# A change to a kernel

A Trainium2 kernel in raw Bass. Each change is traced through the code before it is run; then its result is given, and at the end why.

## The inputs

From the reference program:

~~~python
D_MODEL = 1024
BATCH = 1
SEQ = 256
DEPTH = 2
DEC_BATCH = 8
DEC_SEQ = 1
PAST_LEN = 2048
PAGE_SIZE = 128
S5_GROUP = 16
S5_STATE = 64
S5_WIDTH = D_MODEL
S5_GROUPS = S5_WIDTH // S5_GROUP
SSD_WIDTH = D_MODEL
SSD_HEAD_DIM = 64
SSD_HEADS = SSD_WIDTH // SSD_HEAD_DIM
SSD_GROUPS = 4
SSD_HEADS_PER_GROUP = SSD_HEADS // SSD_GROUPS
SSD_STATE = 128
SSD_CONV = 4
SSD_CONV_DIM = SSD_WIDTH + 2 * SSD_GROUPS * SSD_STATE
RET_HEADS = 4
RET_QK_DIM = 128
RET_V_DIM = 256
RET_QK_WIDTH = RET_HEADS * RET_QK_DIM
RET_WIDTH = RET_HEADS * RET_V_DIM
ROPE_BASE = 10000.0
N_BRANCH = 3
D_FF = 4 * D_MODEL
CHUNK = 128
EPS = 1e-6
IN_SIZES = (S5_WIDTH, SSD_WIDTH, SSD_CONV_DIM, SSD_HEADS, RET_QK_WIDTH, RET_QK_WIDTH, RET_WIDTH, RET_WIDTH, N_BRANCH * D_MODEL)
N_IN = sum(IN_SIZES)
kernel_name = "hybrid_s5_ssd_retention_gated_decoder_step"
F32 = jnp.float32
~~~

The reference program's inputs, by name, type and shape:

~~~text
x_prompt: float32 [1, 256, 1024]
x_sample: float32 [8, 1, 1024]
state_s5_re: float32 [2, 8, 64, 64]
state_s5_im: float32 [2, 8, 64, 64]
state_ssd: float32 [2, 8, 16, 64, 128]
state_conv: float32 [2, 8, 3, 2048]
state_ret: float32 [2, 8, 4, 256, 128]
norm1_w: float32 [2, 1024]
w_in: float32 [2, 1024, 10256]
s5_a_re: float32 [2, 64, 64]
s5_a_im: float32 [2, 64, 64]
s5_log_dt: float32 [2, 64]
s5_b_re: float32 [2, 64, 64, 16]
s5_b_im: float32 [2, 64, 64, 16]
s5_c_re: float32 [2, 64, 16, 64]
s5_c_im: float32 [2, 64, 16, 64]
s5_d: float32 [2, 1024]
w_s5_out: float32 [2, 1024, 2048]
ssd_conv_w: float32 [2, 4, 2048]
ssd_conv_b: float32 [2, 2048]
ssd_dt_bias: float32 [2, 16]
ssd_a_log: float32 [2, 16]
ssd_d: float32 [2, 16]
ssd_norm_w: float32 [2, 1024]
w_ssd_out: float32 [2, 1024, 1024]
w_ret_out: float32 [2, 1024, 1024]
w_out: float32 [2, 1024, 1024]
norm2_w: float32 [2, 1024]
w_mlp_up: float32 [2, 1024, 4096]
w_mlp_down: float32 [2, 4096, 1024]
final_norm_w: float32 [1024]
~~~

## The kernel

This version passes the check below. Parts that the changes do not touch are left out, as marked.

~~~python
import math
from contextlib import ExitStack
import numpy as np
import concourse.bass as bass
from concourse import mybir
F32 = mybir.dt.float32
ALU = mybir.AluOpType
ACT = mybir.ActivationFunctionType
P = 128
D_MODEL = 1024
SEQ = 256
DEPTH = 2
SAMPLES = 8
PAST_LEN = 2048
TOK = SEQ + SAMPLES
NB = D_MODEL // P
D_FF = 4096
S5_GROUPS, S5_STATE, S5_CH = 64, 64, 16
PAIRS = S5_GROUPS // 2
LIFT = 4
CHUNKS = SEQ // LIFT
HEADS, HEAD_DIM, SSD_G, SSD_N = 16, 64, 4, 128
CONV_DIM = 2048
CB = CONV_DIM // P
TAPS = 4
XC_W = TAPS - 1 + SEQ + SAMPLES * TAPS
CONV_OUT = XC_W - (TAPS - 1)
# ... lines 28 to 32 left out
SCORE_W = SEQ + P
RING = 4
TWO_PI = 2.0 * math.pi
C_IDENT, C_ONES, C_MASK = 0, 128, 256
# ... lines 37 to 43 left out
CONST_W = C_WEND + 2 * RET_H
# ... lines 45 to 75 left out
O_CONST = 0
O_PRM = O_CONST + CONST_W
PRM_W = 600
O_H = O_PRM + PRM_W
O_XN = O_H + NB * TOK
# ... lines 81 to 84 left out
O_G = O_Z + NB * TOK
O_QK = O_G + NB * TOK
O_V = O_QK + NB * TOK
O_XC = O_V + NB * TOK
O_R = O_XC + CB * XC_W
# ... lines 90 to 97 left out
O_DTS = O_R
O_VTOK = O_DTS + 8 * TOK
O_VW = O_VTOK + NB * TOK
O_BTOK = O_VW + 2048
O_SC = O_BTOK + 1024
# ... lines 103 to 105 left out
O_TMP = O_DEC + 3072
O_STOUT = O_TMP + 2048
O_ZG = O_STOUT + 1024
O_M = O_ZG + NB * TOK
SB_W = max(O_SM + 2048, O_M + NB * TOK)
# ... lines 111 to 123 left out
def mixer_fills(lyr):
    s5_inputs = ["cre0", "cre1", "cim0", "cim1", "h0", "cs"] + [f"G{i}" for i in range(16)]
    head = ["prm", "s5p", "n1"] + s5_inputs if lyr == 0 else ["prm", "s5p"] + s5_inputs + ["n1"]
# ... lines 127 to 143 stand in the diff
                 ("s5b", 0): 5, ("s5b", 2): 6, ("s5b", 3): 7}
FILL = {}
_bank, _count = 0, [0, 0, 0, 0]
for _l in range(DEPTH):
    for _n in mixer_fills(_l):
        _bank = 0 if _n in ("Y00", "Y10") else (_bank + 1) % 4
        _count[_bank] += 1
# ... lines 151 to 162 stand in the diff
    {**{("x0", 2 + k): [k] for k in range(6)}, **{("x1", b): [6 + b] for b in range(8)}, ("qk", 0): [14], ("qk", 1): [15]},
]
JOIN_AFTER = [5, 13]
def build_trunk(nc, t):
    ctx = ExitStack()
    with ctx:
        arena = ctx.enter_context(nc.sbuf_tensor("arena", [P, SB_W], F32))
        small = ctx.enter_context(nc.sbuf_tensor("small", [P, 192], F32))
# ... lines 171 to 175 left out
        def sem(name):
            return ctx.enter_context(nc.semaphore(name))
        def view(off, *dims, p0=0, p1=P):
            n = int(np.prod(dims))
            ap = arena[p0:p1, off:off + n]
            names = "abcd"[:len(dims)]
            if len(dims) > 1:
                ap = ap.rearrange(f"p ({' '.join(names)}) -> p {' '.join(names)}",
                                  **{k: d for k, d in zip(names, dims)})
            return ap
        ident = view(O_CONST + C_IDENT, P)
# ... lines 187 to 200 left out
        xn = view(O_XN, NB, TOK)
# ... lines 202 to 206 left out
        qk = view(O_QK, NB, TOK)
        v = view(O_V, NB, TOK)
        hid = view(O_HID, 32, TOK)
        xc = view(O_XC, CB, XC_W)
# ... lines 211 to 228 left out
        bank_filled = [sem(f"bank_filled{i}") for i in range(4)]
        bank_drained = [sem(f"bank_drained{i}") for i in range(4)]
# ... lines 231 to 236 stand in the diff
            def __init__(self, eng, semaphore):
                self.eng, self.sem, self.n = eng, semaphore, 0
            def step(self, ins):
                ins.then_inc(self.sem, 1)
# ... lines 241 to 246 left out
        def fills_of(lyr):
            def bank(name):
                return banks[4 + FILL[lyr, name][0]]
            def filled(eng, name):
                eng.wait_ge(bank_filled[FILL[lyr, name][0]], FILL[lyr, name][1])
            def drained(eng, name):
                eng.wait_ge(bank_drained[FILL[lyr, name][0]], FILL[lyr, name][1])
            def is_drained(ins, name):
                ins.then_inc(bank_drained[FILL[lyr, name][0]], 1)
# ... lines 256 to 283 left out
        vtok, vw = view(O_VTOK, 2, D_MODEL), view(O_VW, 2, D_MODEL)
        btok = view(O_BTOK, 2, 512)
        sc = view(O_SC, 2, SCORE_W)
        seg, ex = view(O_SEG, 2, SCORE_W), view(O_EXP, 2, SCORE_W)
# ... lines 288 to 293 stand in the diff
        head_rms = view(O_SEG, 4, TOK)
        vs, ys = view(O_PRM + PR_VS, NB, SAMPLES), small[:, 0:64].rearrange("p (a b) -> p a b", a=NB)
# ... lines 296 to 298 left out
        with nc.Block() as block:
# ... lines 300 to 361 left out
            def _(pe):
# ... lines 363 to 382 left out
                def prep(lyr):
                    s = of_layer[lyr]
                    bank, filled, drained, _ = fills_of(lyr)
                    def open_fill(name):
                        b, f = FILL[lyr, name]
                        if f > 1:
                            pe.wait_ge(bank_drained[b], f - 1)
                        return banks[4 + b]
                    def close_fill(ins, name):
                        ins.then_inc(bank_filled[FILL[lyr, name][0]], 1)
# ... lines 393 to 430 left out
                def mixer(lyr, with_prep):
                    s = of_layer[lyr]
                    bank, filled, drained, _ = fills_of(lyr)
                    _, s5_vectors, c_and_states, s5_input_matrices = prep(lyr)
                    def open_fill(name):
                        b, f = FILL[lyr, name]
                        if f > 1:
                            pe.wait_ge(bank_drained[b], f - 1)
                        return banks[4 + b]
                    def close_fill(ins, name):
                        ins.then_inc(bank_filled[FILL[lyr, name][0]], 1)
                    def unit(name, rhs, ready=None, before=None):
                        n = LOADS_PER_LAYER * lyr + UNITS.index(name)
                        for b in range(8):
                            c = b // 2
                            if before:
                                before(b)
                            if b % 2 == 0:
                                pe.wait_ge(w_landed[c], n * 16 + 16)
                            bank_free(lyr, name, b)
                            for k in range(8):
                                if ready and b == 0:
                                    pe.wait_ge(s[ready], k + 1)
                                mm = pe.matmul(banks[b % 4][:, 0:TOK], ring[:, c, k, (b % 2) * P:(b % 2) * P + P],
                                               rhs[:, k, :], start=(k == 0), stop=(k == 7))
                            mm.then_inc(proj_filled, 1)
# ... lines 457 to 510 left out
                    def s5_outputs(hf):
                        if hf == 0:
                            pe.wait_ge(s["scan_done"], 2)
                        for i in range(4):
# ... lines 515 to 526 left out
                            close_fill(mm, nm)
                    def in_g(b):
                        if b == 0:
                            s5_toeplitz(0)
                        elif b == 4:
# ... lines 532 to 548 stand in the diff
                        for j in range(4):
                            mm = pe.transpose(o[:, j * P:(j + 1) * P],
                                              sv[:, 73 + 2 * j:75 + 2 * j, :].rearrange("p a b -> p (a b)"), ident)
                        close_fill(mm, "nss")
                        o = open_fill("nsp")
                        close_fill(pe.transpose(o[0:64, 0:P], sv[:, 72, :], ident), "nsp")
                        pe.wait_ge(s["dtw_in"], 16)
                        o = open_fill("dt")
# ... lines 557 to 562 stand in the diff
                        elif b == 5:
                            s5_outputs(1)
                    unit("z", xn, before=in_z)
# ... lines 566 to 579 left out
                    def ret_outputs(hh):
# ... lines 581 to 584 left out
                        for ph in range(2):
                            vcol = (2 * hh + ph) * P
# ... lines 587 to 604 left out
                    def end_states(name, half, left, right):
# ... lines 606 to 610 left out
                        close_fill(mm, name)
                    drained(pe, "rk1")
# ... lines 613 to 629 stand in the diff
                    pe.wait_ge(tables_in, 16)
                    o = open_fill("sc")
                    for i, r in enumerate((DT_AC, DT_DELTA, DT_DW)):
# ... lines 633 to 673 left out
                    def in_reto(m):
                        if m > 0:
                            head_outputs(m - 1)
                        if m % 2 and m < 7:
                            gg = (m + 1) // 2
# ... lines 679 to 689 stand in the diff
                    drained(pe, "sb1")
                    for half in range(2):
                        end_states(f"sst{half}", half, lambda tb, b: vw[:, tb, b * P:(b + 1) * P],
                                   lambda tb, b: btok[:, tb, (b // 2) * P:(b // 2 + 1) * P])
                    return unit, mean_square
                def mlp(lyr, unit, mean_square, prep_next):
                    s = of_layer[lyr]
                    def in_up(j):
                        def at_block(b):
                            if (j, b) == (0, 2):
                                mean_square("n2", sq_n2, 2)
                            if prep_next:
                                vectors, s5_vectors, c_and_states, s5_input_matrices = prep_next
                                if (j, b) == (0, 4):
                                    vectors()
                                elif (j, b) == (0, 7):
                                    s5_vectors()
                                elif (j, b) == (2, 5):
                                    c_and_states()
                                elif (j, b) == (2, 7):
                                    s5_input_matrices(0)
                                elif (j, b) == (3, 5):
                                    s5_input_matrices(1)
# ... lines 713 to 756 left out
                for lyr in range(DEPTH):
                    more = lyr + 1 < DEPTH
                    unit, mean_square = mixer(lyr, lyr == 0)
# ... lines 760 to 762 left out
            def _(act):
                def copy(out, in_, scale=1.0):
                    return nc.scalar.activation(out, in_, ACT.Copy, scale=scale)
# ... lines 766 to 775 left out
                def prep(lyr):
                    s = of_layer[lyr]
                    bank, filled, drained, is_drained = fills_of(lyr)
# ... lines 779 to 826 left out
                    def keep_c_and_states():
                        for ri, nm in enumerate(("cre", "cim")):
                            for i in range(2):
                                filled(act, f"{nm}{i}")
                                src = bank(f"{nm}{i}").rearrange("p (m g c) -> p m g c", g=2, c=16)
# ... lines 832 to 840 left out
                def root_mean(lyr, out, name, width):
                    bank, filled, drained, is_drained = fills_of(lyr)
                    filled(act, name)
                    is_drained(nc.scalar.activation(out, bank(name)[:, 0:TOK], ACT.Sqrt, scale=1.0 / width, bias=eps), name)
                def mixer(lyr, with_prep):
                    s = of_layer[lyr]
                    bank, filled, drained, is_drained = fills_of(lyr)
# ... lines 848 to 901 left out
                    def keep_toeplitz(hf):
                        filled(act, f"K{hf}")
                        for j in range(4):
                            src = bank(f"K{hf}")[32 * j:32 * j + 32, :].rearrange("p (i c) -> p i c", i=4)
                            for r in range(LIFT):
                                ins = copy(toep[32 * r:32 * r + 32, j:16:4, 32 * r:P], src[:, :, 0:P - 32 * r])
                        is_drained(ins, f"K{hf}")
                    def keep_outputs(hf):
# ... lines 910 to 913 left out
                        for mm in range(4):
                            rows = slice(32 * mm, 32 * mm + 32)
# ... lines 916 to 923 left out
                    def in_g(b):
                        if b == 0:
                            act.wait_ge(s["conv_silu"], PER_LAYER["conv_silu"] * lyr + 16)
                            keep_toeplitz(0)
                        elif b == 4:
                            keep_outputs(0)
                    drain_unit(lyr, "g", g_block, before=in_g)
                    def load_state(n):
# ... lines 932 to 951 stand in the diff
                        return v[:, blk, SEQ + b:SEQ + b + 1]
                    def keep_s5_states():
                        filled(act, "nss")
                        is_drained(copy(news.rearrange("p a b -> p (a b)"), bank("nss")[:, :]), "nss")
                        filled(act, "nsp")
                        is_drained(copy(newp, bank("nsp")[0:64, 0:P]), "nsp")
                    def store_s5_states():
                        drained(act, "nss")
# ... lines 960 to 970 left out
                    def in_z(b):
                        if b == 0:
                            act.wait_ge(s["newst_ready"], 1)
                            filled(act, "K1")
                        elif b == 2:
                            keep_toeplitz(1)
                        elif b == 5:
                            keep_outputs(1)
# ... lines 979 to 984 stand in the diff
                    for k in range(NB):
                        act.wait_ge(s["gelu_arg"], PER_LAYER["gelu_arg"] * lyr + k + 1)
                        tanh(u[:, k, :], u[:, k, :], math.sqrt(2.0 / math.pi)).then_inc(s["gelu_tanh"], 1)
                    for hh in range(4):
                        filled(act, f"ry{hh}")
# ... lines 990 to 995 stand in the diff
                    nc.scalar.activation(dts[:, DT_E, :], dts[:, DT_E, :], ACT.Exp, scale=-1.0).then_inc(s["dt_exp"], 1)
                    def store_states(pfx, dst):
                        for half in range(2):
                            filled(act, f"{pfx}{half}")
                            is_drained(copy(stout[:, 4 * half:4 * half + 4, :],
                                            bank(f"{pfx}{half}")[:, :].rearrange("p (a b) -> p a b", a=4)), f"{pfx}{half}")
                        for half in range(2):
                            drained(act, f"{pfx}{half}")
# ... lines 1004 to 1007 left out
                    def ret_sample(unit_name, b):
                        if (unit_name, b) in RET_SAMPLE_AT:
                            outer_products(RET_SAMPLE_AT[unit_name, b], ret_v)
                    drain_unit(lyr, "s5a", lambda b, ps: copy(zr[:, b, :], ps, 0.25), before=lambda b: ret_sample("s5a", b))
                    act.wait_ge(s["z_silu"], PER_LAYER["z_silu"] * lyr + 8)
                    def in_s5b(b):
                        ret_sample("s5b", b)
                        if b == 3:
                            act.wait_ge(s["acum_ready"], 1)
                            nc.scalar.activation(dts[:, DT_DW, 0:SEQ], dts[:, DT_AC, 0:SEQ], ACT.Exp, scale=-1.0,
                                                 bias=dts[:, DT_AC, SEQ - 1:SEQ]).then_inc(s["wend_exp"], 1)
                            nc.scalar.activation(dts[:, DT_RHS, 8:16], dts[:, DT_LA, SEQ:TOK], ACT.Exp).then_inc(s["dt_rows"], 1)
                        if b == 4:
                            store_state(7)
                            act.wait_ge(s["ret_yc"], 1)
                        if b >= 4:
                            for k in (2 * b - 8, 2 * b - 7):
# ... lines 1025 to 1031 stand in the diff
                            for hh in range(4):
                                root_mean(lyr, head_rms[:, hh, :], f"rn{hh}", RET_P)
                    drain_unit(lyr, "gate0", gate0_block, before=in_gate0)
                    filled(act, "sc")
                    is_drained(copy(cols, bank("sc")[:, 0:232]), "sc")
                    for tb in range(2):
                        filled(act, f"sb{tb}")
                        is_drained(copy(btok[:, tb, :], bank(f"sb{tb}")[:, :]), f"sb{tb}")
                    def exponentials(m):
# ... lines 1041 to 1043 left out
                        for h2 in range(2):
                            nc.scalar.activation(ex[:, h2, :], seg[:, h2, :], ACT.Exp).then_inc(s["exp_ready"], 1)
                    def ssd_v(blk, b):
                        return vs[:, blk, b:b + 1]
                    def in_reto(b):
                        exponentials(b)
                        if b % 2:
# ... lines 1051 to 1057 stand in the diff
                    store_state(15)
# ... lines 1059 to 1072 stand in the diff
                    for k in range(NB):
                        unit_drained(act, lyr, "wo", k + 1)
                        copy(xn[:, k, :], h[:, k, :], prm[:, PR_N2 + k:PR_N2 + k + 1]).then_inc(s["xw2_ready"], 1)
                        nc.scalar.activation(sq_n2[:, k, :], h[:, k, :], ACT.Square).then_inc(s["squares2"], 1)
                    act.wait_ge(s["st_out"], 16)
# ... lines 1078 to 1168 left out
            def _(dve):
                V = nc.vector
                def add_square(chain, squares, squares_sem, k, last_sem):
# ... lines 1172 to 1174 left out
                    ins = V.tensor_tensor(squares[:, 0, :], squares[:, 0, :], squares[:, k, :], ALU.add)
# ... lines 1176 to 1181 left out
                def prep(lyr, chain):
                    s = of_layer[lyr]
                    bank, filled, drained, is_drained = fills_of(lyr)
# ... lines 1185 to 1297 left out
                def mixer(lyr, chain, first):
                    s = of_layer[lyr]
                    bank, filled, drained, is_drained = fills_of(lyr)
# ... lines 1301 to 1325 left out
                    for mm in range(4):
                        src = u[32 * mm:32 * mm + 32, :, :]
# ... lines 1328 to 1330 left out
                        ins = V.tensor_copy(u4[96:128, mm:PAIRS:4, 72:80], src[:, :, SEQ:TOK])
# ... lines 1332 to 1339 left out
                    def conv_silu(k):
# ... lines 1341 to 1352 left out
                        V.tensor_tensor(qk[:, k, :], qk[:, k, :], zr[:, k, :], ALU.add).then_inc(s["rope_done"], 1)
# ... lines 1354 to 1361 left out
                    for k in range(CB):
# ... lines 1363 to 1367 left out
                        for tap in range(1, TAPS):
                            wt = w0 + CB * tap
                            ins = V.scalar_tensor_tensor(y, xc[:, k, tap:tap + CONV_OUT], prm[:, wt:wt + 1], y,
# ... lines 1371 to 1382 left out
                    def output_matrices(hf):
# ... lines 1384 to 1399 left out
                        for g2 in range(2):
                            hv, cc = slice(64 * g2, 64 * g2 + 64), slice(16 * g2, 16 * g2 + 16)
                            for ri in range(2):
                                ins = V.tensor_copy(bblk[hv, ri, :, cc], bb[hv, ri, lo:hi, :])
                                if g2 + ri < 2:
                                    chain.step(ins)
                        ins.then_inc(s["e_ready"], 1)
                    for nm in ("cre0", "cre1", "cim0", "cim1"):
                        drained(dve, nm)
                    dve.wait_ge(s["wide_zero"], PER_LAYER["wide_zero"] * (lyr + 1))
                    output_matrices(0)
# ... lines 1411 to 1418 stand in the diff
                        dve.wait_ge(s["scan_done"], part + 1)
                    def silu_g(k):
                        unit_drained(dve, lyr, "g", k + 1)
                        V.scalar_tensor_tensor(g[:, k, :], zr[:, k, :], 1.0, g[:, k, :], ALU.add, ALU.mult)\
                            .then_inc(s["g_silu"], 1)
# ... lines 1424 to 1426 left out
                    output_matrices(1)
# ... lines 1428 to 1448 stand in the diff
                        drained(dve, f"Y{k // 4}{k % 4}")
                        chain.link(V.scalar_tensor_tensor(zr[:, k, :], u[:, k, :], prm[:, PR_D + k:PR_D + k + 1], zr[:, k, :],
                                                          ALU.mult, ALU.add))
                        chain.link(V.scalar_tensor_tensor(u[:, k, :], zr[:, k, :], 0.044715, zr[:, k, :], ALU.mult, ALU.mult))
                        V.scalar_tensor_tensor(u[:, k, :], u[:, k, :], 1.0, zr[:, k, :], ALU.add, ALU.mult)\
                            .then_inc(s["gelu_arg"], 1)
# ... lines 1455 to 1462 left out
                    V.tensor_tensor(E_, X, S_, ALU.max).then_inc(s["dt_abs"], 1)
# ... lines 1464 to 1494 left out
                    V.tensor_tensor_scan(AC[:, 0:SEQ], ones[0:HEADS, 0:1].to_broadcast([HEADS, SEQ]), LA[:, 0:SEQ], 0.0,
                                         ALU.mult, ALU.add).then_inc(s["acum_ready"], 1)
                    V.tensor_copy(RH[:, 0:8], DL[:, SEQ:TOK]).then_inc(s["dt_rows"], 1)
                    V.tensor_copy(RH[:, 16:17], c16[0:HEADS, 2:3]).then_inc(s["dt_rows"], 1)
                    for k in range(NB):
                        unit_drained(dve, lyr, "z", k + 1)
                        V.scalar_tensor_tensor(zg[:, k, :], m_[:, k, :], 1.0, zg[:, k, :], ALU.add, ALU.mult)\
# ... lines 1502 to 1508 stand in the diff
                    for k in range(NB):
                        unit_drained(dve, lyr, "s5b", k + 1)
                        V.scalar_tensor_tensor(m_[:, k, :], m_[:, k, :], 1.0, zr[:, k, :], ALU.add, ALU.mult)\
                            .then_inc(s["gates_m"], 1)
                    for hh in range(4):
                        inverse_root(f"rn{hh}", head_rms[:, hh, :], head_rms[:, hh, :])
                        for k in (2 * hh, 2 * hh + 1):
                            chain.step(V.tensor_tensor(v[:, k, :], v[:, k, :], head_rms[:, hh, :], ALU.mult))
# ... lines 1517 to 1523 stand in the diff
                            .then_inc(s["gates_m"], 1)
                    drained(dve, "sc")
                    per_block = cols[:, 96:232].rearrange("p (k n) -> p k n", k=NB)
                    chain.step(V.tensor_tensor(vs, xc[:, 0:NB, SEQ:TOK], per_block[:, :, 0:8], ALU.mult))
                    for i in range(4):
                        filled(dve, f"sv{i}")
                        tb, half = i // 2, i % 2
                        src = bank(f"sv{i}")[:, :].rearrange("p (a b) -> p a b", a=8)
# ... lines 1532 to 1547 left out
                    def log_decays(m):
# ... lines 1549 to 1551 left out
                        for h2 in range(2):
                            hd = 2 * m + h2
                            src = bank(f"sa{m}")[:, h2 * SEQ:(h2 + 1) * SEQ]
                            V.tensor_scalar(seg[:, h2, 0:SEQ], src, cols[:, hd:hd + 1], 0.0, ALU.subtract, ALU.min)
                            ins = V.tensor_scalar(seg[:, h2, SEQ:SCORE_W], src[:, P:SEQ], cols[:, 16 + hd:17 + hd], 0.0,
# ... lines 1557 to 1562 left out
                    for m in range(8):
# ... lines 1564 to 1568 left out
                        is_drained(V.scalar_tensor_tensor(xc[:, m, 0:SEQ], xc[:, m, 0:SEQ], per_block[:, m, 16:17],
                                                          bank(f"sy{m}")[:, 0:SEQ], ALU.mult, ALU.add), f"sy{m}")
                        if m % 2:
                            advance(8 + m // 2, ssd_decay)
                    for b in range(4, 8):
# ... lines 1574 to 1580 stand in the diff
                    chain.link(V.tensor_tensor(xc[:, 0:NB, SEQ:TOK], vs, ys, ALU.add))
                    for k in range(NB):
                        V.tensor_tensor(xc[:, k, 0:TOK], xc[:, k, 0:TOK], zg[:, k, :], ALU.mult).then_inc(s["ssd_yz"], 1)
                    for k in range(NB):
                        unit_drained(dve, lyr, "gate2", k + 1)
                        chain.link(V.scalar_tensor_tensor(u[:, k, :], zr[:, k, :], 1.0, u[:, k, :], ALU.add, ALU.mult))
                        V.tensor_tensor(m_[:, k, :], m_[:, k, :], u[:, k, :], ALU.add).then_inc(s["gates_m"], 1)
# ... lines 1588 to 1595 left out
                        V.tensor_tensor(m_[:, k, :], m_[:, k, :], u[:, k, :], ALU.add).then_inc(s["merged"], 1)
# ... lines 1597 to 1655 left out
                bank, filled, drained, is_drained = fills_of(0)
# ... lines 1657 to 1681 left out
            def _(pool):
                G = nc.gpsimd
                chain = Chain(pool, pool_step)
                def layer(lyr):
                    s = of_layer[lyr]
                    bank, filled, drained, is_drained = fills_of(lyr)
                    pool.wait_ge(proj_filled, block_at(lyr, "u") + 8)
                    pool.wait_ge(s["xn_ready"], NB)
                    G.memset(u4[:, :, 0:8], 0.0).then_inc(s["pool_zero"], 1)
                    G.memset(u4[:, :, 72:80], 0.0).then_inc(s["pool_zero"], 1)
                    G.memset(sv[:, 8, :], 0.0).then_inc(s["pool_zero"], 1)
                    G.memset(xc[:, :, 0:TAPS - 1], 0.0).then_inc(s["pool_zero"], 1)
                    pool.wait_ge(s["pairs_joined"], 1)
# ... lines 1695 to 1710 stand in the diff
                    fac = lambda ap: ap.rearrange("p (i m) -> p i m", i=2)[:, None, :, :].to_broadcast([P, SAMPLES, 2, PAIRS])
                    chain.link(G.tensor_tensor(prod, h0, fac(a1r), ALU.mult))
                    chain.link(G.tensor_tensor(add, add, prod, ALU.add))
                    chain.link(G.tensor_tensor(prod[:, :, ::-1, :], h0, fac(a1i), ALU.mult))
                    G.tensor_tensor(add, add, prod, ALU.add).then_inc(s["newst_ready"], 1)
                    def add_pairs(squared):
                        for hh in range(4):
# ... lines 1718 to 1730 stand in the diff
_INS = ["x_prompt", "x_sample", "state_s5_re", "state_s5_im", "state_ssd", "state_conv", "state_ret", "norm1_w", "w_in",
        "s5_a_re", "s5_a_im", "s5_log_dt", "s5_b_re", "s5_b_im", "s5_c_re", "s5_c_im", "s5_d", "w_s5_out",
        "ssd_conv_w", "ssd_conv_b", "ssd_dt_bias", "ssd_a_log", "ssd_d", "ssd_norm_w", "w_ssd_out", "w_ret_out",
        "w_out", "norm2_w", "w_mlp_up", "w_mlp_down", "final_norm_w"]
_OUTS = [("y_prompt", (1, SEQ, D_MODEL)), ("y_sample", (SAMPLES, 1, D_MODEL))]
# ... lines 1736 to 1756 left out
~~~

## The check

Each version is built for the chip and then run in the instruction-level simulator with its race detector on. The run must end, and the outputs must be finite and agree with the reference within bounds. A version can fail by a data race, a semaphore race, a deadlock, NaN or inf, wrong values, a read of memory that it has not written, or a refusal by the build. The simulator fills memory that was never written with NaN and refuses most reads of bytes that still belong to an earlier tile.

## Change 1, to the kernel above

~~~diff
--- before.py
+++ after.py
@@ -127,17 +127,16 @@
     return (
         head + [f"V{i}" for i in range(16)] + [f"tail{i}" for i in range(4)]
         + [f for hf in range(2) for f in ([f"K{hf}"] + [f"Y{hf}{i}" for i in range(4)])]
-        + ["nss", "nsp", "dt"]
+        + ["nss", "nsp", "dt", "rows"]
         + [f"rv{i}" for i in range(4)]
         + ["rs0", "rs1", "rk0", "rk1", "ry0", "rs2", "ry1", "rs3", "ry2", "ry3", "rst0", "rst1"]
-        + [f for b in range(8) for f in (f"rkb{b}", f"rqb{b}")] + [f"rn{h}" for h in range(4)]
+        + [f"rn{h}" for h in range(4)]
         + ["sc"] + [f"sv{i}" for i in range(4)] + ["sb0", "sb1"]
         + ["ss0", "sa0"]
         + [f for m in range(8) for f in (([f"sy{m - 1}"] if m else [])
                                          + ([f"ss{(m + 1) // 2}"] if m % 2 and m < 7 else [])
-                                         + ([f"sa{m + 1}"] if m < 7 else [])
-                                         + ([f"skb{m // 2}", f"sqb{m // 2}"] if m % 2 else []))] + ["sy7"]
-        + [f for b in range(4, 8) for f in (f"skb{b}", f"sqb{b}")] + [f"sn{h}" for h in range(4)]
+                                         + ([f"sa{m + 1}"] if m < 7 else []))] + ["sy7"]
+        + [f"sn{h}" for h in range(4)]
         + ["sst0", "sst1", "n2"]
     )
 RET_SAMPLE_AT = {("s5a", 0): 0, ("s5a", 1): 1, ("s5a", 3): 2, ("s5a", 5): 3, ("s5a", 7): 4,
@@ -151,12 +150,14 @@
         FILL[_l, _n] = (_bank, _count[_bank])
 PR_N1, PR_N2, PR_D, PR_SN, PR_CB, PR_CW, PR_FN, PR_ROWS = 0, 8, 16, 24, 32, 48, 112, 120
 PR_DTW, PR_C16, PR_COLS, PR_VS = 120, 248, 256, 488
-PER_LAYER = dict(conv_y=16, conv_t=16, conv_silu=16, gelu_arg=8, gelu_tanh=8, rope_done=8, g_silu=8, z_silu=8, exp_ready=16, exp_masked=16, wide_zero=8)
+PER_LAYER = dict(gates_m=24, ssd_yz=8, scan_step=96, pair_sums=8,
+                 conv_y=16, conv_t=16, conv_silu=16, gelu_arg=8, gelu_tanh=8, rope_done=8, g_silu=8, z_silu=8, exp_ready=16, exp_masked=16, wide_zero=8,
+                 outer_ready=16, advanced=16, rows_out=16, picked=2, rows_in=32, spread=16)
 SEMS = """square_sum vec_in s5_in b_in c_in h0_in convst_in head_in dtw_in raw_ready squares xn_ready prm_ready
     s5a_cols trig_arg trig_ready pool_zero u4_ready bd_ready tails_out pairs_joined scan_done newst_ready
-    s5st_out e_ready gelu_done st_out pair_sums dec_in0 dec_in1 dec_in2 dec_out0 dec_out1 dec_out2 ret_yc
-    retsq ret_norm gates_m dt_abs dt_exp alog_exp acum_ready wend_exp dt_rows ssd_yz ssdsq ssd_norm
-    merged hid_ready scan_step xw2_ready squares2 fin_raw chunk_used""".split()
+    s5st_out e_ready gelu_done st_out dec_in0 dec_in1 dec_in2 dec_out0 dec_out1 dec_out2 ret_yc
+    retsq ret_norm dt_abs dt_exp alog_exp acum_ready wend_exp dt_rows ssdsq ssd_norm
+    merged hid_ready xw2_ready squares2 fin_raw chunk_used""".split()
 CONV_TANH_AT = [
     {**{("x1", 5 + i): [2 * i, 2 * i + 1] for i in range(3)}, **{("qk", b): [6 + b] for b in range(8)},
      ("v", 0): [14], ("v", 1): [15]},
@@ -231,6 +232,7 @@
         counted = {n: sem(n) for n in PER_LAYER}
         of_layer = [{**counted, **{n: sem(f"{n}_{i}") for n in SEMS}} for i in range(DEPTH)]
         dve_step, act_step, pool_step = sem("dve_step"), sem("act_step"), sem("pool_step")
+        scratch = nc.dram_tensor("sample_rows", (DEPTH, 2, SAMPLES, NB, P), F32).ap()
         def unit_drained(eng, lyr, name, n):
             eng.wait_ge(dve_drained if name in DVE_UNITS else act_drained, drained_at(lyr, name) + n)
         class Chain:
@@ -288,6 +290,10 @@
         dec = view(O_DEC, 3, NB, P)
         outer = view(O_TMP, 2, NB, P)
         stout = view(O_STOUT, NB, P)
+        rows = view(O_STOUT + 640, 2, P, p1=64)
+        picked = [small[:, 0:64], view(O_PRM + PR_VS, 64)]
+        rows4 = [arena[0:P:32, o:o + 2 * NB * P] for o in (O_SC, O_QK)]
+        kq = [view(O_VW, 2, NB, P), view(O_DTS, 2, NB, P)]
         zg = view(O_ZG, NB, TOK)
         m_ = view(O_M, NB, TOK)
         sq8 = view(O_VTOK, NB, TOK)
@@ -532,17 +538,11 @@
                             s5_outputs(0)
                     unit("v", xn)
                     unit("g", xn, before=in_g)
-                    def spread(name, column):
-                        o = open_fill(name)
-                        for j in range(4):
-                            mm = pe.transpose(o[:, j * P:(j + 1) * P], column(j).to_broadcast([P, P]), ident)
-                        close_fill(mm, name)
-                    def spread_ret(b):
-                        spread(f"rkb{b}", lambda j: qk[:, 4 + j, SEQ + b:SEQ + b + 1])
-                        spread(f"rqb{b}", lambda j: qk[:, j, SEQ + b:SEQ + b + 1])
-                    def spread_ssd(b):
-                        spread(f"skb{b}", lambda j: xc[:, 8 + j, SEQ + b:SEQ + b + 1])
-                        spread(f"sqb{b}", lambda j: xc[:, 12 + j, SEQ + b:SEQ + b + 1])
+                    def sample_rows():
+                        pe.wait_ge(s["picked"], PER_LAYER["picked"] * (lyr + 1))
+                        o = open_fill("rows")
+                        pe.transpose(o[0:64, 0:P], picked[0], ident)
+                        close_fill(pe.transpose(o[0:64, P:2 * P], picked[1], ident), "rows")
                     def s5_states_and_steps():
                         pe.wait_ge(s["newst_ready"], 1)
                         o = open_fill("nss")
@@ -557,6 +557,7 @@
                         for k in range(8):
                             mm = pe.matmul(o[0:HEADS, 0:TOK], dtw[:, k, :], xn[:, k, :], start=(k == 0), stop=(k == 7))
                         close_fill(mm, "dt")
+                        sample_rows()
                     def in_z(b):
                         if b == 2:
                             s5_toeplitz(1)
@@ -613,17 +614,12 @@
                     for half in range(2):
                         end_states(f"rst{half}", half, lambda tb, b: vtok[:, tb, b * P:(b + 1) * P],
                                    lambda tb, b: btok[:, tb, (b // 2) * P:(b // 2 + 1) * P])
-                    def ret_sample(unit_name):
-                        def at_block(b):
-                            if (unit_name, b) in RET_SAMPLE_AT:
-                                spread_ret(RET_SAMPLE_AT[unit_name, b])
-                        return at_block
-                    unit("s5a", u, ready="gelu_done", before=ret_sample("s5a"))
-                    unit("s5b", u, before=ret_sample("s5b"))
+                    unit("s5a", u, ready="gelu_done")
+                    unit("s5b", u)
                     def group_means(pfx, groups=range(4)):
                         for hh in groups:
                             o = open_fill(f"{pfx}{hh}")
-                            pe.wait_ge(s["pair_sums"], 4 * (pfx == "sn") + hh + 1)
+                            pe.wait_ge(s["pair_sums"], PER_LAYER["pair_sums"] * lyr + 4 * (pfx == "sn") + hh + 1)
                             close_fill(pe.matmul(o[:, 0:TOK], ones, sq8[:, 2 * hh, :], start=True, stop=True), f"{pfx}{hh}")
                     unit("gate0", xn, before=lambda b: group_means("rn") if b == 1 else None)
                     pe.wait_ge(s["dt_rows"], 4)
@@ -679,11 +675,9 @@
                             scores(f"ss{gg}", xc[:, 8 + gg, :], xc[:, 12 + gg, :])
                         if m < 7:
                             head_decays(m + 1)
-                        if m % 2:
-                            spread_ssd(m // 2)
                     unit("reto", v, ready="ret_norm", before=in_reto)
                     head_outputs(7)
-                    unit("gate2", xn, before=lambda b: spread_ssd(4 + b // 2) if b % 2 == 0 else None)
+                    unit("gate2", xn)
                     unit("gate1", xn, before=lambda b: group_means("sn", (b - 3, b - 2)) if b in (3, 5) else None)
                     unit("ssdo", xc[:, :, 0:TOK], ready="ssd_norm")
                     unit("wo", m_, ready="merged")
@@ -932,20 +926,31 @@
                         if n >= 3:
                             act.wait_ge(s[f"dec_out{n % 3}"], 16 * (n // 3))
                         act.dma_start(dec[:, n % 3, :, :], states["rs"[n // 8]][0][n % 8]).then_inc(s[f"dec_in{n % 3}"], 16)
+                    def advanced(n):
+                        act.wait_ge(s["advanced"], PER_LAYER["advanced"] * lyr + n)
+                    def keep_rows():
+                        filled(act, "rows")
+                        is_drained(copy(rows, bank("rows")[0:64, 0:2 * P].rearrange("p (a b) -> p a b", a=2)), "rows")
+                        drained(act, "rows")
+                        act.dma_start(scratch[lyr].rearrange("w b k n -> (b k) w n"), rows)\
+                           .then_inc(s["rows_out"], 16)
+                    def load_rows():
+                        for w in range(2):
+                            act.dma_start(rows4[w], scratch[lyr, w].rearrange("(q b) k n -> q (b k n)", q=4))\
+                               .then_inc(s["rows_in"], 16)
                     def store_state(n):
-                        drained(act, f"{'rs'[n // 8]}qb{n % 8}")
+                        advanced(n + 1)
                         act.dma_start(states["rs"[n // 8]][1][n % 8], dec[:, n % 3, :, :]).then_inc(s[f"dec_out{n % 3}"], 16)
                     def outer_products(n, vcol):
-                        pfx, b = "rs"[n // 8], n % 8
+                        b, keys = n % 8, 4 if n < 8 else 0
                         if n < 15:
                             load_state(n + 1)
-                        filled(act, f"{pfx}kb{b}")
+                        act.wait_ge(s["spread"], PER_LAYER["spread"] * lyr + n + 1)
                         if n >= 2:
-                            drained(act, f"{'rs'[(n - 2) // 8]}qb{(n - 2) % 8}")
+                            advanced(n - 1)
                         for blk in range(NB):
-                            c = (blk // 2) * P
-                            ins = copy(outer[:, b % 2, blk, :], bank(f"{pfx}kb{b}")[:, c:c + P], vcol(blk, b))
-                        is_drained(ins, f"{pfx}kb{b}")
+                            ins = copy(outer[:, b % 2, blk, :], kq[n // 8][:, n % 2, keys + blk // 2, :], vcol(blk, b))
+                        ins.then_inc(s["outer_ready"], 1)
                         if b > 0:
                             store_state(n - 1)
                     def ret_v(blk, b):
@@ -979,6 +984,7 @@
                             load_state(0)
                     drain_unit(lyr, "z", z_block, before=in_z)
                     keep_s5_states()
+                    keep_rows()
                     for i in range(4):
                         filled(act, f"rv{i}")
                         is_drained(copy(vtok[:, i // 2, (i % 2) * 512:(i % 2) * 512 + 512], bank(f"rv{i}")[:, :]), f"rv{i}")
@@ -990,6 +996,8 @@
                         is_drained(copy(v[:, 2 * hh:2 * hh + 2, 0:SEQ],
                                         bank(f"ry{hh}")[:, :].rearrange("p (a b) -> p a b", a=2)), f"ry{hh}")
                     store_s5_states()
+                    act.wait_ge(s["rows_out"], PER_LAYER["rows_out"] * (lyr + 1))
+                    load_rows()
                     act.wait_ge(s["head_in"], 48)
                     nc.scalar.activation(c16[0:HEADS, 3:4], c16[0:HEADS, 1:2], ACT.Exp).then_inc(s["alog_exp"], 1)
                     act.wait_ge(s["dt_abs"], 1)
@@ -1025,7 +1033,7 @@
                                 nc.scalar.activation(sq8[:, k, :], v[:, k, :], ACT.Square).then_inc(s["retsq"], 1)
                     drain_unit(lyr, "s5b", lambda b, ps: tanh(m_[:, b, :], ps, 0.25), before=in_s5b)
                     def gate0_block(b, ps):
-                        act.wait_ge(s["gates_m"], b + 1)
+                        act.wait_ge(s["gates_m"], PER_LAYER["gates_m"] * lyr + b + 1)
                         return tanh(zr[:, b, :], ps)
                     def in_gate0(b):
                         if b == 2:
@@ -1051,7 +1059,7 @@
                             outer_products(8 + b // 2, ssd_v)
                     drain_unit(lyr, "reto", lambda b, ps: copy(u[:, b, :], ps), before=in_reto)
                     def gate2_block(b, ps):
-                        act.wait_ge(s["gates_m"], 9 + b)
+                        act.wait_ge(s["gates_m"], PER_LAYER["gates_m"] * lyr + 9 + b)
                         return tanh(zr[:, b, :], ps)
                     drain_unit(lyr, "gate2", gate2_block,
                                before=lambda b: outer_products(12 + b // 2, ssd_v) if b % 2 == 0 else None)
@@ -1059,14 +1067,14 @@
                     def in_gate1(b):
                         if b < 4:
                             for k in (2 * b, 2 * b + 1):
-                                act.wait_ge(s["ssd_yz"], k + 1)
+                                act.wait_ge(s["ssd_yz"], PER_LAYER["ssd_yz"] * lyr + k + 1)
                                 nc.scalar.activation(sq8[:, k, :], xc[:, k, 0:TOK], ACT.Square).then_inc(s["ssdsq"], 1)
                         if b in (4, 6):
                             for gg in (b - 4, b - 3):
                                 root_mean(lyr, head_rms[:, gg, :], f"sn{gg}", 2 * P)
                     drain_unit(lyr, "gate1", lambda b, ps: tanh(qk[:, b, :], ps), before=in_gate1)
                     def ssdo_block(b, ps):
-                        act.wait_ge(s["gates_m"], 17 + b)
+                        act.wait_ge(s["gates_m"], PER_LAYER["gates_m"] * lyr + 17 + b)
                         return copy(u[:, b, :], ps)
                     drain_unit(lyr, "ssdo", ssdo_block)
                     fetch_sqrt_table()
@@ -1411,8 +1419,12 @@
                     dve.wait_ge(tables_in, 16)
                     for k in range(NB):
                         rotary(k)
+                    dve.wait_ge(s["rope_done"], PER_LAYER["rope_done"] * (lyr + 1))
+                    dve.wait_ge(s["conv_silu"], PER_LAYER["conv_silu"] * (lyr + 1))
+                    for i, src in enumerate((qk[:, :, SEQ:TOK], xc[:, 8:CB, SEQ:TOK])):
+                        V.tensor_copy(picked[i].rearrange("p (b k) -> p k b", k=NB), src).then_inc(s["picked"], 1)
                     fill_tmp = view(O_SM + 1024, CHUNKS // 4, 2, PAIRS)
-                    dve.wait_ge(s["scan_step"], 3 * CHUNKS // 2)
+                    dve.wait_ge(s["scan_step"], PER_LAYER["scan_step"] * lyr + 3 * CHUNKS // 2)
                     for part in range(2):
                         js = slice(part * CHUNKS // 4, (part + 1) * CHUNKS // 4)
                         add_advanced(halves(9)[:, js, 0], halves(8)[:, js, 0], fill_tmp).then_inc(s["scan_done"], 1)
@@ -1428,21 +1440,19 @@
                     for k in range(4, NB):
                         silu_g(k)
                     def advance(n, factor):
-                        pfx, b, place = "rs"[n // 8], n % 8, n % 3
-                        drained(dve, f"{pfx}kb{b}")
+                        b, place, queries = n % 8, n % 3, 0 if n < 8 else 4
+                        dve.wait_ge(s["outer_ready"], PER_LAYER["outer_ready"] * lyr + n + 1)
                         dve.wait_ge(s[f"dec_in{place}"], 16 * (n // 3 + 1))
                         for blk in range(NB):
                             st = dec[:, place, blk, :]
                             chain.step(V.scalar_tensor_tensor(st, st, factor(blk, b), outer[:, b % 2, blk, :],
                                                               ALU.mult, ALU.add))
                         chain.wait()
-                        filled(dve, f"{pfx}qb{b}")
                         for blk in range(NB):
-                            c = (blk // 2) * P
                             ins = V.tensor_tensor_reduce(outer[:, b % 2, blk, :], dec[:, place, blk, :],
-                                                         bank(f"{pfx}qb{b}")[:, c:c + P], 1.0, 0.0, ALU.mult, ALU.add,
+                                                         kq[n // 8][:, n % 2, queries + blk // 2, :], 1.0, 0.0, ALU.mult, ALU.add,
                                                          ys[:, blk, b:b + 1])
-                        is_drained(ins, f"{pfx}qb{b}")
+                        ins.then_inc(s["advanced"], 1)
                     def ret_gamma(blk, b):
                         return gam[blk // 2]
                     def gelu_argument(k):
@@ -1502,7 +1512,7 @@
                             .then_inc(s["z_silu"], 1)
                     for b in range(8):
                         advance(b, ret_gamma)
-                    drained(dve, "rqb7")
+                    dve.wait_ge(s["advanced"], PER_LAYER["advanced"] * lyr + 8)
                     V.tensor_copy(v[:, :, SEQ:TOK], ys).then_inc(s["ret_yc"], 1)
                     dve.wait_ge(s["wend_exp"], 1)
                     V.tensor_tensor(DW[:, 0:SEQ], DW[:, 0:SEQ], DL[:, 0:SEQ], ALU.mult).then_inc(s["dt_rows"], 1)
@@ -1517,7 +1527,7 @@
                         chain.wait()
                         for k in (2 * hh, 2 * hh + 1):
                             V.tensor_tensor(v[:, k, :], v[:, k, :], g[:, k, :], ALU.mult).then_inc(s["ret_norm"], 1)
-                    dve.wait_ge(s["gates_m"], 8)
+                    dve.wait_ge(s["gates_m"], PER_LAYER["gates_m"] * lyr + 8)
                     for k in range(NB):
                         unit_drained(dve, lyr, "gate0", k + 1)
                         V.scalar_tensor_tensor(m_[:, k, :], zr[:, k, :], 1.0, m_[:, k, :], ALU.add, ALU.mult)\
@@ -1574,7 +1584,7 @@
                         advance(8 + b, ssd_decay)
                     chain.step(V.tensor_tensor(vs, xc[:, 0:NB, SEQ:TOK],
                                                per_block[:, :, 16:17].to_broadcast([P, NB, SAMPLES]), ALU.mult))
-                    drained(dve, "sqb7")
+                    dve.wait_ge(s["advanced"], PER_LAYER["advanced"] * lyr + 16)
                     chain.wait()
                     for i in range(8):
                         drained(dve, f"sy{i}")
@@ -1695,16 +1705,16 @@
                     both = trig.rearrange("p a b c -> p (a b c)")[:, 0:128].rearrange("p (w i m) -> p w i m", w=2, i=2)
                     for step in range(CHUNKS // 2):
                         if step > 0:
-                            pool.wait_ge(s["scan_step"], 3 * step)
+                            pool.wait_ge(s["scan_step"], PER_LAYER["scan_step"] * lyr + 3 * step)
                         now = sv[:, 8 + 2 * step:9 + 2 * step, :].to_broadcast([P, 2, 64])
                         new = sv[:, 10 + 2 * step:11 + 2 * step, :].rearrange("p o (i m) -> p (o i) m", i=2)
                         G.tensor_tensor(both.rearrange("p w i m -> p w (i m)"), a8w, now, ALU.mult)\
                             .then_inc(s["scan_step"], 1)
-                        pool.wait_ge(s["scan_step"], 3 * step + 1)
+                        pool.wait_ge(s["scan_step"], PER_LAYER["scan_step"] * lyr + 3 * step + 1)
                         G.tensor_tensor(new, new, both[:, 0, :, :], ALU.add).then_inc(s["scan_step"], 1)
-                        pool.wait_ge(s["scan_step"], 3 * step + 2)
+                        pool.wait_ge(s["scan_step"], PER_LAYER["scan_step"] * lyr + 3 * step + 2)
                         G.tensor_tensor(new, new, both[:, 1, ::-1, :], ALU.add).then_inc(s["scan_step"], 1)
-                    pool.wait_ge(s["scan_step"], 3 * CHUNKS // 2)
+                    pool.wait_ge(s["scan_step"], PER_LAYER["scan_step"] * lyr + 3 * CHUNKS // 2)
                     prod = trig.rearrange("p a b c -> p (a b c)").rearrange("p (s i m) -> p s i m", s=SAMPLES, i=2)
                     h0 = sv[:, 0:SAMPLES, :].rearrange("p s (i m) -> p s i m", i=2)
                     add = sv[:, 73:81, :].rearrange("p s (i m) -> p s i m", i=2)
@@ -1718,13 +1728,36 @@
                             pool.wait_ge(s[squared], 2 * hh + 2)
                             G.tensor_tensor(sq8[:, 2 * hh, :], sq8[:, 2 * hh, :], sq8[:, 2 * hh + 1, :], ALU.add)\
                                 .then_inc(s["pair_sums"], 1)
+                    def spread_row(n):
+                        if n == 0:
+                            pool.wait_ge(s["rows_in"], PER_LAYER["rows_in"] * (lyr + 1))
+                        elif n == 8:
+                            filled(pool, "sc")
+                        if n >= 2 and n % 8 >= 2:
+                            pool.wait_ge(s["advanced"], PER_LAYER["advanced"] * lyr + n - 1)
+                        q, o = n % 8 // 2, (O_SC, O_QK)[n // 8] + n % 2 * NB * P
+                        G.partition_broadcast(kq[n // 8][:, n % 2, :, :].rearrange("p k n -> p (k n)"),
+                                              arena[32 * q:32 * q + 1, o:o + NB * P]).then_inc(s["spread"], 1)
+                        pool.wait_ge(s["spread"], PER_LAYER["spread"] * lyr + n + 1)
+                    pool.wait_ge(s["newst_ready"], 1)
+                    for n in range(8):
+                        spread_row(n)
                     add_pairs("retsq")
+                    pool.wait_ge(s["pair_sums"], PER_LAYER["pair_sums"] * lyr + 4)
+                    spread_row(8)
+                    spread_row(9)
                     for hd in range(HEADS):
                         pool.wait_ge(s["exp_ready"], PER_LAYER["exp_ready"] * lyr + hd + 1)
                         if hd % 4 == 0:
                             drained(pool, f"ss{hd // 4}")
                         G.tensor_tensor(ex[:, hd % 2, :], ex[:, hd % 2, :], sc[:, (hd // 4) % 2, :], ALU.mult)\
                             .then_inc(s["exp_masked"], 1)
+                        if hd in (9, 13, 15):
+                            pool.wait_ge(s["exp_masked"], PER_LAYER["exp_masked"] * lyr + hd + 1)
+                        if hd in (9, 13):
+                            spread_row(10 + (hd - 9) // 4)
+                    for n in range(12, 16):
+                        spread_row(n)
                     add_pairs("ssdsq")
                 for lyr in range(DEPTH):
                     layer(lyr)
~~~

### Trace

1. The hunks.
- `mixer_fills`: adds fill "rows" after "dt"; drops rkb/rqb/skb/sqb fills; bank rotation and counts shift.
- `PER_LAYER`/`SEMS`: gates_m, ssd_yz, scan_step, pair_sums become shared across layers; new outer_ready, advanced, rows_out, picked, rows_in, spread.
- DRAM `scratch` (2,2,8,8,128).
- Views: `rows` at O_STOUT+640 (64 partitions), `picked` in `small[:, 0:64]` and O_PRM+488, `rows4` at O_SC and O_QK (partitions 0,32,64,96, 2048 columns), `kq` at O_VW and O_DTS (2048 columns each).
- PE: the spreads go, `sample_rows` comes after "dt"; pair_sums offset.
- ACT: `keep_rows`, `load_rows`; `outer_products` and `store_state` wait on spread and advanced; counter offsets.
- DVE: copies into `picked`; `advance` reads `kq`; counter offsets.
- Pool: scan_step offsets; `spread_row` by `partition_broadcast`.

2. Counters. scan_step: 32 steps × 3 = 96, matching `3 * CHUNKS // 2` = 96. gates_m: waits run to 17+7 = 24; three loops of 8. pair_sums: two `add_pairs` × 4 = 8. ssd_yz 8. rows_out one DMA, 16. rows_in two DMAs, waited at the full 32. spread, outer_ready, advanced: 16 each. picked: 2 increments, waited at 2·(lyr+1). All constants agree.

3. Layout. `picked[i]` column is b·8+k; the transpose puts it on partition (b k); `scratch` is written as "(b k) w n" and read as q (b k n), so sample 2q+b sits on partition 32q at offset b·1024. `spread_row`: q = n%8//2, offset n%2·1024; n=5 gives partition 64, offset 1024, sample 5. Keys for n<8 are qk blocks 4..7 (`keys = 4`), for n≥8 xc blocks 8..11 (`keys = 0`), as in the removed spreads. The values match.

4. The "rows" path. `picked` is copied after waits on rope_done and conv_silu. PE waits on picked; ACT waits `filled(act, "rows")`, copies, waits `drained(act, "rows")`, then issues the DMA, and waits rows_out before `load_rows`. `picked[0]` aliases `ys` and `picked[1]` aliases `vs`; their first writes (`advance(0)`, and the multiply after `drained(dve, "sc")`) lie behind outer_ready(0) ← spread ← rows_in ← rows_out ← "rows" filled, so the PE reads are done. `rows` aliases `stout`, next written by `store_states`, which is defined after the rows_out wait in ACT's text; its calls are left out.

5. Does `load_rows` overwrite live data? rows4[1] covers qk columns 0..2047 of 2112. ACT issues it after `filled(act, "ry3")`. In fill order rs0..rs3, rk0, rk1 precede ry3, and matmuls complete in program order (the Trainium skill, "TensorE: Matmul & The Clock Gate"), so the PE reads of qk have ended. rows4[0] starts at O_SC: 768 columns of `sc`, then the regions of lines 103 to 105, left out. The retention scores in `sc` feed ry0..ry3, also complete. Later, `tanh(qk[:, b, :], ps)` in gate1 follows `store_state(15)` → `advanced(16)` ← spread 16, so the broadcasts from qk are over.

6. Is rows4[0] overwritten while Pool still reads it? `head_rms = view(O_SEG, ...)` is first written in gate0 at b == 2, after ACT's `outer_products(7)` waited spread 8. `seg`, `ex` and SSD scores come later still. Closed by that wait.

7. `kq[0]` in `vw`, n = 0..7. Slot n%2 is rewritten for n≥2 after `advanced ≥ n-1`, that is DVE's `advance(n-2)`, which itself waited outer_ready for n-2: n=2 waits 1, n=7 waits 6. Both readers are covered. Before n=0, the retention `end_states` uses `vtok` and `btok`, not `vw`. The SSD writes of `vw` (lines 1532 to 1547, left out) come after `advanced ≥ 8` on DVE.

8. `kq[1]` at O_DTS: 2048 of the 8·264 = 2112 columns of `dts`, on all 128 partitions. n=8 writes columns 0..1023, n=9 columns 1024..2047. Its guards include rows_in and `filled(pool, "sc")`. Who touches `dts`, and is each access complete when "sc" is filled?
- ACT's DT_DW and DT_RHS exponentials carry wend_exp and dt_rows.
- DVE's RH copies and `DW * DL` carry dt_rows. That is 4 increments: one ACT, three DVE. PE has `pe.wait_ge(s["dt_rows"], 4)` before `open_fill("sc")`.
- AC scan: acum_ready → ACT → wend_exp → DVE → dt_rows.
- PE reads DT_AC, DT_DELTA, DT_DW and the RHS rows inside fill "sc"; these are complete at its close.

9. What reads `dts` after "sc"? Fills sa0..sa7 follow "sc". `log_decays` treats `bank(f"sa{m}")[:, h2*SEQ:(h2+1)*SEQ]` as the cumulative decay of head 2m+h2 along all 256 tokens, on every partition, and subtracts the per-token column `cols[:, hd]`. `head_decays(m + 1)` runs on PE inside `in_reto` up to m=6, long after spread 8 and 9. It needs the cumulative sums as an SBUF operand. Two places hold them: `dts[:, DT_AC, 0:SEQ]` and `cols`, the copy of "sc". The removed `spread` idiom, a transpose of `column.to_broadcast([P, P])`, makes such a row from a column of `cols`; a selector matmul would make it from `dts`. The body lies in lines 633 to 673, left out, so which operand it reads cannot be fixed from the print.

10. What the print does show: no wait ties spread 8 or 9 to the sa0 fill. If `head_decays` reads DT_AC, the Pool write to `kq[1]` meets the PE read of sa0 with nothing between them, a data race on every schedule. If it reads `cols`, `filled(pool, "sc")` is the exact last use. The printed lines carry no read of `dts` beyond "sc": `ssd_decay` and `per_block` belong to `cols[:, 96:232]`, and `cols[:, 0:32]` holds DT_AC for both token blocks.

11. `kq[1]` reuse. n=10 waits advanced ≥ 9, n=15 waits ≥ 14; n=8, 9 are first writes. Next layer's `dts` writes follow DVE's `advanced ≥ 16`.

12. Deadlock in the SSD part? Pool: spread 8, 9; hd 0..9; spread 10; hd 10..13; spread 11; hd 14, 15; spreads 12..15. ACT at reto b=5: `exponentials(5)` posts hd 10, 11, then `outer_products(10)` waits spread 11, issued after hd 9; it needs advanced ≥ 9, given by DVE at m=1. At b=7: `exponentials(7)`, then `outer_products(11)` waits spread 12, after hd 13, needing advanced ≥ 10 from m=3. DVE m=5 needs sy5, which needs hd 10, 11; Pool reaches them after spread 10. No cycle. n=12..15 alternate spread, outer, advance in order. The retention part: ACT waits spread 1 at s5a b=0, and Pool needs only newst_ready and rows_in, both earlier.

13. Removed waits. `filled(dve, qb)` and `drained(dve, kb)` are replaced by outer_ready, which lies behind spread. `drained(act, qb)` becomes `advanced`. Pool neighbours: each broadcast is followed by its own spread wait and preceded by waits on newst_ready, pair_sums, exp_masked; this meets the warning in the Trainium skill, "GPSIMD Engine Reference", that consecutive Pool instructions are no barrier. The first `add_pairs("ssdsq")` follows spread 15's wait.

14. Legality. `partition_broadcast` reads SBUF from partitions 0, 32, 64, 96; the Trainium skill does not say more on that op. The partition step of 32 in `rows4` is on dim 0 of a DMA. `tensor_tensor_reduce` now has two SBUF inputs, both starting at partition 0. Transposes write 64 × 256 fp32 in one bank. SB_W is unchanged.

15. Weighing. No printed line shows a fault. The riskiest new access is the broadcast into `kq[1]` over `dts`, closed for every printed reader by `filled(pool, "sc")` behind `pe.wait_ge(s["dt_rows"], 4)`. An unseen PE read of DT_AC in `head_decays`, or an unseen overlap of rows4[0], would surface as a data race. The forecast is a pass with real residual risk.

Verdict before the run: it passes the check (chance of passing: 57 in 100).

### Result

The version passed the check. It also gave the right result on a Trainium2 chip.

## Why change 1 passed

A near version failed with a data race:

~~~text
RaceCondition: Serialization hazard (Pool instruction with Q7 core 2 reading SBUF partitions 32-47 then Pool instruction with Q7 core 0 reading SBUF partitions 32-47): the earlier instruction is Pool instruction #291 and engine Pool is only synchronized with Pool instructions through #289 when the current instruction issues; two Q7 cores both reading, or both writing, the same 16 SBUF partitions at the same time can corrupt data and hang the Pool engine (seen on trn2 hardware). Make the Pool engine wait for the earlier instruction's completion before it issues the current one.
Earlier instruction:
[cut]
~~~

From that version to this one:

~~~diff
--- before.py
+++ after.py
@@ -1754,5 +1754,5 @@
                             .then_inc(s["exp_masked"], 1)
                         if hd in (9, 13, 15):
-                            pool.wait_ge(s["exp_masked"], hd + 1)
+                            pool.wait_ge(s["exp_masked"], PER_LAYER["exp_masked"] * lyr + hd + 1)
                         if hd in (9, 13):
                             spread_row(10 + (hd - 9) // 4)
~~~

The most fragile place was Pool's own queue. Each `G.partition_broadcast` reads a single partition (`32 * q`), and spreads 10, 11 and 12 come right after a masking `G.tensor_tensor(ex[:, hd % 2, :], ...)` that reads all 128 partitions. The message states the deciding rule: two Q7 cores reading the same 16 partitions at once can corrupt data and hang Pool. The Trainium skill, "GPSIMD Engine Reference", says consecutive Pool instructions are no barrier between cores, describing a read after another core's write. On trn2 this has been seen to corrupt data and hang the engine, as the message says; no chip run of the near version is shown.

The guard is `pool.wait_ge(s["exp_masked"], PER_LAYER["exp_masked"] * lyr + hd + 1)`. `exp_masked` is shared by both layers, 16 increments each. The near version waited for `hd + 1`: in layer 1 that is 10, 14 and 16, all met by layer 0's 16, while 26, 30 and 32 are needed.

The pair is likely the multiply at hd = 9 (core 2, partitions 32-47) and `spread_row(10)`, where q = 10 % 8 // 2 = 1 selects partition 32. The message does not name it. The broadcast's own `advanced` wait, 25, concerns DVE's `advance(8)` and does not cover that multiply. Layer 0 has the same thresholds in both versions.

The trace in hindsight. Step 13 decided it by naming the exp_masked wait before the broadcasts, though it ran no layer-1 thresholds and cited the write-then-read warning rather than the read-read rule.

Step 13 is false in "each broadcast is ... preceded by waits on newst_ready, pair_sums, exp_masked": those precede n = 0, 8, 10, 11 and 12; the other eleven follow the previous broadcast's spread wait.

Steps 5, 6, 7 and 9 to 11 rested on left-out lines: the regions after `sc`, the SSD writes of `vw`, the body of `head_decays`, the next layer's writes of `dts`. The simulator run found no race over `dts` or `rows4[0]`, which settles those doubts for the check; the chip run gave the right result.

To carry over. When a change puts `partition_broadcast` on Pool next to other Pool instructions, check that each broadcast waits for the previous Pool instruction to complete. Where that semaphore is shared across layers, work out the last layer's threshold with the `PER_LAYER` offset.
